# A change to a kernel

A Trainium2 kernel in Tile. Each change is traced through the code before it is run; then its result is given, and at the end why.

## The inputs

From the reference program:

~~~python
D_MODEL = 1024
BATCH = 1
SEQ = 2048
DEPTH = 1
N_META = 16
MIX_WIDTH = D_MODEL
POOL_WIDTH = MIX_WIDTH // 2
POOL_WINDOWS = (2, 4, 8, 16)
POOL_GROUPS = len(POOL_WINDOWS)
POOL_GROUP_DIM = POOL_WIDTH // POOL_GROUPS
ATTN_WIDTH = MIX_WIDTH - POOL_WIDTH
N_HEADS = 4
V_DIM = ATTN_WIDTH // N_HEADS
QK_DIM = V_DIM // 2
QK_COLS = N_HEADS * 2 * QK_DIM
IN_COLS = POOL_WIDTH + 2 * QK_COLS + ATTN_WIDTH
D_FF = 2816
CONV_WIDTH = 3
Q_BLOCK = 128
EPS = 1e-6
kernel_name = "hymba_pool_diffattn_convglu"
_drawn_inputs = setup_inputs
def setup_inputs(seed: int = 0) -> dict:
    key = jax.random.key(seed)
    ks = jax.random.split(key, 20)
    f32 = jnp.float32
    nrm = lambda k, shape, s: (jax.random.normal(k, shape, f32) * s)
    Dp = DEPTH
    return {
        "x": nrm(ks[0], (BATCH, SEQ, D_MODEL), 1.0),
        "meta_tokens": nrm(ks[1], (N_META, D_MODEL), 1.0),
        "norm_mix_g": 1.0 + nrm(ks[2], (Dp, D_MODEL), 0.02),
        "w_in": nrm(ks[3], (Dp, D_MODEL, IN_COLS), D_MODEL ** -0.5),
        "w_pool": nrm(ks[4], (Dp, POOL_GROUPS, POOL_GROUP_DIM, POOL_GROUP_DIM), POOL_GROUP_DIM ** -0.5),
        "b_pool": nrm(ks[5], (Dp, POOL_GROUPS, POOL_GROUP_DIM), 0.02),
        "pool_scale": 1.0 + nrm(ks[6], (Dp, POOL_WIDTH), 0.05),
        "q_norm_g": 1.0 + nrm(ks[7], (Dp, QK_DIM), 0.02),
        "k_norm_g": 1.0 + nrm(ks[8], (Dp, QK_DIM), 0.02),
        "lambda_q1": nrm(ks[9], (Dp, QK_DIM), 0.1),
        "lambda_k1": nrm(ks[10], (Dp, QK_DIM), 0.1),
        "lambda_q2": nrm(ks[11], (Dp, QK_DIM), 0.1),
        "lambda_k2": nrm(ks[12], (Dp, QK_DIM), 0.1),
        "subln_g": 1.0 + nrm(ks[13], (Dp, V_DIM), 0.02),
        "w_out": nrm(ks[14], (Dp, MIX_WIDTH, D_MODEL), MIX_WIDTH ** -0.5),
        "norm_ffn_g": 1.0 + nrm(ks[15], (Dp, D_MODEL), 0.02),
        "w_up": nrm(ks[16], (Dp, D_MODEL, 2 * D_FF), D_MODEL ** -0.5),
        "conv_w": nrm(ks[17], (Dp, CONV_WIDTH, 2 * D_FF), 0.3) + jnp.array([0.0, 0.0, 1.0], f32)[None, :, None],
        "conv_b": nrm(ks[18], (Dp, 2 * D_FF), 0.02),
        "w_down": nrm(ks[19], (Dp, D_FF, D_MODEL), D_FF ** -0.5),
    }
def setup_inputs(seed=0):
    import zlib
    import numpy as np
    out = dict(_drawn_inputs(seed))
    spreads = {}
    factors = {'b_pool': 4.328,
     'q_norm_g': 5.251,
     'k_norm_g': 5.686,
     'lambda_q1': 7.69,
     'lambda_k1': 8.0,
     'subln_g': 5.651,
     'norm_ffn_g': 3.887,
     'conv_b': 4.372,
     'pool_scale': 4.313,
     'lambda_q2': 8.0,
     'lambda_k2': 8.0}
    for name, (base, spread) in spreads.items():
        noise = np.random.default_rng([zlib.crc32(name.encode()), seed]).standard_normal(out[name].shape)
        drawn = base * np.exp(spread * noise) if base else spread * noise
        out[name] = __import__('jax').numpy.asarray(drawn.astype(out[name].dtype))
    for name, factor in factors.items():
        out[name] = (out[name] * factor).astype(out[name].dtype)
    return out
~~~

## The kernel

This version passes the check below. Parts that the changes do not touch are left out, as marked.

~~~python
from contextlib import ExitStack
import concourse.bass as bass
import concourse.tile as tile
from concourse import mybir
from concourse.masks import make_identity
from concourse._compat import with_exitstack
F32 = mybir.dt.float32
F32R = mybir.dt.float32r
BF16 = mybir.dt.bfloat16
AF = mybir.ActivationFunctionType
ALU = mybir.AluOpType
AX = mybir.AxisListType
PSUM = bass.MemoryType.PSUM
P = 128
D = 1024
KC = D // P
NX = 2048
NM = 16
L = NX + NM
NB = NX // P
H = 4
DH = 64
FF = 2816
NF = FF // P
EPS = 1e-6
WINDOWS = (2, 4, 8, 16)
LAM_INIT = 0.2
# ... lines 28 to 35 stand in the diff
    tc: tile.TileContext,
    x, meta, norm_mix_g, w_in, w_pool, b_pool, pool_scale, q_norm_g, k_norm_g,
    lq1, lk1, lq2, lk2, subln_g, w_out, norm_ffn_g, w_up, conv_w, conv_b, w_down, out,
):
    nc = tc.nc
    nc.scalar.preload_act_table_set("natural_log_exp_and_others")
    x2 = x[0]
    out2 = out[0]
# ... lines 44 to 51 stand in the diff
    make_identity(nc, ident)
    ident_bf = const.tile([P, P], BF16, name="ident_bf")
    nc.vector.tensor_copy(ident_bf, ident)
    mask_f = const.tile([P, P], F32, name="mask_f")
    nc.gpsimd.memset(mask_f, 0.0)
    nc.gpsimd.affine_select(
        out=mask_f, in_=mask_f, pattern=[[-1, P]], compare_op=ALU.is_ge,
        fill=NEG, base=0, channel_multiplier=1,
    )
    mask_bf = const.tile([P, P], BF16, name="mask_bf")
    nc.vector.tensor_copy(mask_bf, mask_f)
# ... lines 63 to 71 left out
    nc.vector.tensor_scalar(qgain, qgain, DH ** -0.5, None, ALU.mult)
    sub_g = const.tile([P, 1], F32, name="sub_g")
    nc.sync.dma_start(sub_g, subln_g.rearrange("o d -> d o"))
    nc.vector.tensor_scalar(sub_g, sub_g, 1.0 - LAM_INIT, None, ALU.mult)
    bp = const.tile([P, 4], F32, name="bp")
    nc.sync.dma_start(bp, b_pool[0].rearrange("g p -> p g"))
    psc = const.tile([P, 4], F32, name="psc")
    nc.sync.dma_start(psc, pool_scale[0].rearrange("(g p) -> p g", p=P))
    lamv = const.tile([P, 4, DH], F32, name="lamv")
    for i, t in enumerate((lq1, lk1, lq2, lk2)):
        nc.sync.dma_start(lamv[:, i, :], t[0].partition_broadcast(P))
    lamp = const.tile([P, 2, DH], F32, name="lamp")
    nc.vector.tensor_tensor(lamp, lamv[:, 0::2, :], lamv[:, 1::2, :], ALU.mult)
    lams = const.tile([P, 2], F32, name="lams")
    nc.vector.tensor_reduce(lams, lamp, AX.X, ALU.add)
# ... lines 87 to 89 left out
    nc.vector.tensor_tensor(lamrow[:, 1:2], lams[:, 1:2], lams[:, 0:1], ALU.subtract)
    nc.vector.tensor_scalar(lamrow[:, 1:2], lamrow[:, 1:2], LAM_INIT, None, ALU.subtract)
    def rsqrt_small(pool, ms, shape, tag):
# ... lines 93 to 99 left out
        nc.vector.scalar_tensor_tensor(t, y, -0.5, y, ALU.mult, ALU.mult)
        nc.vector.tensor_tensor(t, t, ms, ALU.mult)
        nc.vector.scalar_tensor_tensor(r, t, 1.5, y, ALU.add, ALU.mult)
        return r
    def rms_rows(pool, h, T, tag):
        ss = pool.tile([P, 1], F32, name=f"{tag}_ss")[:T]
        junk = pool.tile([P, D], BF16, name=f"{tag}_junk", bufs=1)[:T]
        nc.scalar.activation(junk, h, AF.Square, accum_out=ss)
        nc.vector.tensor_scalar(ss, ss, 1.0 / D, EPS, ALU.mult, ALU.add)
        return rsqrt_small(pool, ss, [P, 1], tag)
    def split(src, hi, lo):
        nc.scalar.copy(hi, src)
        nc.vector.tensor_tensor(lo, src, hi.bitcast(F32), ALU.subtract)
    def transpose_split(ps_pool, n, T, hi, lo):
        for half in range(2):
            pt = ps_pool.tile([P, 4, P], F32, name="pt")
            for j in range(4):
                kc = half * 4 + j
                nc.tensor.transpose(pt[:, j, :T], n[:T, kc * P:(kc + 1) * P], ident[:T, :T])
            split(pt[:, :, :T], hi[:, half * 4:half * 4 + 4, :T], lo[:, half * 4:half * 4 + 4, :T])
    def mm3(ps, pairs):
        n = len(pairs)
        for i, (a_hi, a_lo, b_hi, b_lo) in enumerate(pairs):
            nc.tensor.matmul(ps, a_hi, b_hi, start=(i == 0), stop=False)
            nc.tensor.matmul(ps, a_hi, b_lo, start=False, stop=False)
            nc.tensor.matmul(ps, a_lo, b_hi, start=False, stop=(i == n - 1))
    LEFT = dict(side="left", reuse_waits="tile")
    RIGHT = dict(side="right", reuse_waits="tile")
    kv = [tc.alloc_tile_pool(name="kv0", bufs=1, **RIGHT), None]
    wip = tc.alloc_tile_pool(name="wip", bufs=1, **RIGHT)
    inp = tc.alloc_tile_pool(name="inp", bufs=2, **RIGHT)
    nrm = tc.alloc_tile_pool(name="nrm", bufs=2, **RIGHT)
    sml = ctx.enter_context(tc.tile_pool(name="sml", bufs=3, **LEFT))
    def load_w(h):
        whi, wlo = [], []
        src = w_in[0, :, 512:2048].rearrange("k (a c) -> k a c", a=3)[:, :, h * P:(h + 1) * P]
        for kc in range(KC):
            raw = wip.tile([P, 3 * P], F32, name="wraw", bufs=2)
            hi = wip.tile([P, 3 * P], F32R, name=f"whi{kc}")
            lo = wip.tile([P, 3 * P], F32R, name=f"wlo{kc}")
            nc.sync.dma_start(raw.rearrange("p (a c) -> p a c", a=3), src[kc * P:(kc + 1) * P])
            split(raw, hi, lo)
            whi.append(hi)
            wlo.append(lo)
        return whi, wlo
    def block(b):
        return (NM, 0) if b < 0 else (P, NM + b * P)
    def norm_block(b, ptr, g_row):
        T, pos = block(b)
        h = nrm.tile([P, D], F32, name="h", bufs=3)
        nc.sync.dma_start(h[:T], meta if b < 0 else x2[b * P:(b + 1) * P, :])
        r = rms_rows(nrm, h[:T], T, "n1")
        n = nrm.tile([P, D], F32, name="n")
        nc.vector.scalar_tensor_tensor(n[:T], h[:T], r, g_row[:T], ALU.mult, ALU.mult)
        if b % 2:
            nT = inp.tile([P, 2, KC, P], F32R, name="nT")
        else:
            nT = nrm.tile([P, 2, KC, P], F32R, name="nTa")
        transpose_split(ptr, n, T, nT[:, 0], nT[:, 1])
        nc.sync.dma_start(
            nT_d[:, :, :, pos:pos + T].rearrange("a k p t -> p (a k) t"),
            nT[:, :, :, :T].rearrange("p a k t -> p (a k) t").bitcast(F32))
        return nT
    def qkv_block(h, b, nT, whi, wlo, ppm, ptr):
        T, pos = block(b)
        ps = ppm.tile([P, 512], F32, name="pm")
        mm3(ps[:T, :3 * P], [(nT[:, 0, kc, :T], nT[:, 1, kc, :T], whi[kc], wlo[kc]) for kc in range(KC)])
        sq = inp.tile([P, 2 * P], F32, name="sq", bufs=1)
        nc.scalar.activation(sq[:T], ps[:T, :2 * P], AF.Square)
        ss = sml.tile([P, 4], F32, name="ssq")[:T]
        nc.vector.tensor_reduce(ss, sq[:T].rearrange("p (a d) -> p a d", d=DH), AX.X, ALU.add)
        nc.vector.tensor_scalar(ss, ss, 1.0 / DH, EPS, ALU.mult, ALU.add)
        vt = inp.tile([P, 2, P], F32R, name="vt")
        split(ps[:T, 2 * P:3 * P], vt[:T, 0], vt[:T, 1])
        nc.sync.dma_start(v_d[h][pos:pos + T], vt[:T].bitcast(F32))
        r2 = rsqrt_small(sml, ss, [P, 4], "qk")
        qn = inp.tile([P, 2 * P], F32, name="qn")
        nc.vector.tensor_tensor(
            qn[:T].rearrange("p (a d) -> p a d", d=DH),
            ps[:T, :2 * P].rearrange("p (a d) -> p a d", d=DH),
            r2.unsqueeze(2).broadcast_to([T, 4, DH]),
            ALU.mult,
        )
        return qn
    def qk_store(h, b, qn, ptr):
        T, pos = block(b)
        pt = ptr.tile([P, 4, P], F32, name="pt")
        qT = inp.tile([P, 2, 2, P], F32R, name="qT")
        for g, gain in enumerate((qgain, kgain)):
            nc.tensor.transpose(pt[:, g, :T], qn[:T, g * P:(g + 1) * P], ident[:T, :T])
            nc.scalar.activation(qT[:, 0, g, :T], pt[:, g, :T], AF.Copy, scale=gain)
            nc.vector.scalar_tensor_tensor(
                qT[:, 1, g, :T], pt[:, g, :T], gain, qT[:, 0, g, :T].bitcast(F32),
                ALU.mult, ALU.subtract,
            )
        nc.sync.dma_start(
            qk_d[h][:, :, :, pos:pos + T].rearrange("a s p t -> p (a s) t"),
            qT[:, :, :, :T].rearrange("p a s t -> p (a s) t").bitcast(F32),
        )
    def alloc_kv(h):
        pool = kv[h % 2]
        ks = pool.tile([P, 2, L], F32R, name=f"ks{h % 2}")
        vs = pool.tile([P, NB, 2, P], F32R, name=f"vs{h % 2}")
        vm = pool.tile([NM, 2, P], F32R, name=f"vm{h % 2}")
        return ks, vs, vm
    def load_kv(h, part, tiles):
        ks, vs, vm = tiles
        t0, t1 = (0 if part == 0 else NM + part * 512), NM + (part + 1) * 512
        for a in range(2):
            nc.sync.dma_start(
                ks[a * DH:(a + 1) * DH, :, t0:t1].bitcast(F32),
                qk_d[h][a, 1, :, t0:t1].rearrange("(c d) t -> d c t", c=2),
            )
        if part == 0:
            nc.sync.dma_start(vm.bitcast(F32), v_d[h][0:NM])
# ... lines 215 to 223 stand in the diff
        nc.sync.dma_start(g_row, norm_mix_g[0].partition_broadcast(P))
# ... lines 225 to 298 stand in the diff
            if b + 2 < NB:
                nTs.append(norm_block(b + 2, ptr, g_row))
            un = u_block(b, nT)
            if last is not None:
                qk_store(0, *last, ptr)
            if b % 4 == 0 and b > 0:
# ... lines 305 to 338 stand in the diff
        o = ap.tile([P, QP], F32, name="o")[:, :N]
        nc.scalar.copy(o, o_ps)
        sq = ap.tile([P, QP], F32, name="osq", bufs=1)[:, :N]
        nc.scalar.activation(sq, o, AF.Square)
        ms = ptr.tile([P, 512], F32, name="pt")[:, :N]
        nc.tensor.matmul(ms, ones_m, sq, start=True, stop=True)
        y = ap.tile([P, QP], F32, name="oy", bufs=1)[:, :N]
        t = ap.tile([P, QP], F32, name="osq", bufs=1)[:, :N]
        nc.scalar.activation(y, ms, AF.Ln, bias=eps_t)
        nc.scalar.activation(y, y, AF.Exp, scale=-0.5)
        nc.gpsimd.tensor_tensor(t, y, y, ALU.mult)
        nc.vector.scalar_tensor_tensor(t, ms, EPS, t, ALU.add, ALU.mult)
        nc.gpsimd.tensor_scalar(t, t, -0.5, 1.5, ALU.mult, ALU.add)
        nc.gpsimd.tensor_tensor(y, y, t, ALU.mult)
        nc.vector.scalar_tensor_tensor(o, o, sub_g, y, ALU.mult, ALU.mult)
        oh = ap.tile([P, 2, QP], F32R, name="oh")
        nc.scalar.copy(oh[:, 0, :N], o)
        nc.gpsimd.tensor_tensor(oh[:, 1, :N], o, oh[:, 0, :N].bitcast(F32), ALU.subtract)
        for dst, sl in stores:
            nc.sync.dma_start(dst, oh[:, :, sl].bitcast(F32))
    def load_q(h, n):
        qs = ap.tile([P, 2, 2, QP], F32R, name="qs")
        p0 = NM + n * QP
        for r in range(2):
            for a in range(2):
                nc.sync.dma_start(
                    qs[r * DH:(r + 1) * DH, :, a, :].bitcast(F32),
                    qk_d[h][a, 0, :, p0:p0 + QP].rearrange("(c d) t -> d c t", c=2),
                )
        return qs
    def scores(qs, n, ks, res):
        for ib in range(2):
# ... lines 371 to 376 left out
            pt = [ap.tile([P, L], F32, name="p1", bufs=P1_BUFS), ap.tile([P, L], F32, name="p2", bufs=P2_BUFS)]
            for c in range(2):
                for ch in range(npc):
                    k0, k1 = cuts[ch:ch + 2]
                    s_ps = pps.tile([P, 512], F32, name="s_ps")
                    src = s_ps[:, :k1 - k0]
                    diag = ch == npc - 1
                    for a in range(2):
                        nc.tensor.matmul(
                            src, qs[:, c, a, ib * P:(ib + 1) * P], ks[:, c, k0:k1],
                            start=(a == 0), stop=(a == 1 and not diag))
                    if diag:
                        nc.tensor.matmul(
                            s_ps[:, k1 - k0 - P:k1 - k0], ident_bf, mask_bf, start=False, stop=True)
                    nc.vector.tensor_reduce(nm[:, c, ch:ch + 1], src, AX.X, ALU.max, negate=True)
                    nc.scalar.activation(
                        pt[c][:, k0:k1], src, AF.Exp, bias=nm[:, c, ch:ch + 1],
                        accum_out=ls[:, c, ch:ch + 1])
                    yield 0.85e-3 * (k1 - k0)
            rr = sml.tile([P, 2], F32, name="rr")
            if npc == 1:
                nc.vector.reciprocal(rr, ls[:, :, 0])
                nc.vector.tensor_tensor(rr, rr, lamrow, ALU.mult)
                fac = rr.unsqueeze(2)
            else:
# ... lines 402 to 404 left out
                nc.vector.tensor_tensor(
                    fac, mn.unsqueeze(2).broadcast_to([P, 2, npc]), nm, ALU.subtract)
                nc.scalar.activation(fac, fac, AF.Exp)
                nc.vector.tensor_tensor(ls, fac, ls, ALU.mult)
                nc.vector.tensor_reduce(rr, ls, AX.X, ALU.add)
                nc.vector.reciprocal(rr, rr)
                nc.vector.tensor_tensor(rr, rr, lamrow, ALU.mult)
                nc.vector.tensor_tensor(fac, fac, rr.unsqueeze(2).broadcast_to([P, 2, npc]), ALU.mult)
            for ch in range(npc):
                k0, k1 = cuts[ch:ch + 2]
                a1 = pt[0][:, k0:k1]
                nc.scalar.activation(a1, a1, AF.Copy, scale=fac[:, 0, ch:ch + 1])
                nc.vector.scalar_tensor_tensor(
                    a1, pt[1][:, k0:k1], fac[:, 1, ch:ch + 1], a1, ALU.mult, ALU.add)
            res.append(pt[0])
    def values(h, n, a, vs, vm):
        o_ps = ppo.tile([P, 512], F32, name="o_ps")[:, :QP]
        def pv(vhi, vlo, at, q0, first, last):
            dst = o_ps[:, q0:]
            nc.tensor.matmul(dst, vhi, at[0], start=first, stop=False)
            nc.tensor.matmul(dst, vhi, at[1], start=False, stop=False)
            nc.tensor.matmul(dst, vlo, at[0], start=False, stop=last)
        pt = ptr.tile([P, 512], F32, name="pt")
        for ib in range(2):
            nc.tensor.transpose(pt[:NM, ib * P:(ib + 1) * P], a[ib][:, 0:NM], ident)
# ... lines 430 to 435 stand in the diff
            for jj in range(2):
                j = 2 * m + jj
                for ib in range(2):
                    if j > 2 * n + ib:
                        continue
                    off = jj * QP + (ib if m < n or jj == 0 else 0) * P
                    nc.tensor.transpose(
# ... lines 443 to 458 stand in the diff
    HEAD = sum(SC) + sum(VL)
    def weave(first, first_total, second, second_total):
        done_a = done_b = 0.0
        a_live = b_live = True
        while a_live or b_live:
            if a_live and (not b_live or done_a <= done_b):
                w = next(first, None)
                a_live = w is not None
                done_a += (w or 0) / first_total
            else:
                w = next(second, None)
                b_live = w is not None
                done_b += (w or 0) / second_total
            if w is not None:
                yield w
    carry = []
    def attend(h, ks, vs, vm):
        qs = load_q(h, 0)
        for n in range(NP):
# ... lines 478 to 480 left out
            if carry:
                va, tot = carry.pop()
                yield from weave(sc, SC[n], va, tot)
            else:
                yield from sc
            carry.append((values(h, n, a, vs, vm), VL[n]))
            qs = nxt
            if n == 0:
                yield None
    def project(h, out):
        whi, wlo = wcur
        tiles = alloc_kv(h)
        last = None
        for b in range(-1, NB):
            T, pos = block(b)
            nT = inp.tile([P, 2, KC, P], F32R, name="nT")
            nc.sync.dma_start(
                nT[:, :, :, :T].rearrange("p a k t -> p (a k) t").bitcast(F32),
                nT_d[:, :, :, pos:pos + T].rearrange("a k p t -> p (a k) t"))
            qn = qkv_block(h, b, nT, whi, wlo, ppm, ptr)
            if last is not None:
                qk_store(h, *last, ptr)
# ... lines 503 to 505 left out
            yield 1
        qk_store(h, *last, ptr)
        load_kv(h, 3, tiles)
        out.append(tiles)
        if h + 1 < H:
            out.append(load_w(h + 1))
    def meta_queries(op):
# ... lines 513 to 515 left out
        for h in range(H):
            nc.sync.dma_start(vm_all[:, :, h, :].bitcast(F32), v_d[h][0:NM])
            for r in range(2):
                rows = slice(r * DH, (r + 1) * DH)
# ... lines 520 to 525 left out
        sm_ps = pps.tile([P, 512], F32, name="s_ps")
# ... lines 527 to 532 left out
        nc.vector.tensor_tensor(
            s8v, sm_ps[:NM, 0:128].rearrange("p (a t) -> p a t", t=NM),
            mask_f[:NM, 0:NM].unsqueeze(1).broadcast_to([NM, 8, NM]), ALU.add)
        sm_m = op.tile([NM, 8], F32, name="sm_m", bufs=1)
        nc.vector.tensor_reduce(sm_m, s8v, AX.X, ALU.max)
        nc.vector.tensor_tensor(s8v, s8v, sm_m.unsqueeze(2).broadcast_to([NM, 8, NM]), ALU.subtract)
        nc.scalar.activation(s8v, s8v, AF.Exp)
        nc.vector.tensor_reduce(sm_m, s8v, AX.X, ALU.add)
        nc.vector.reciprocal(sm_m, sm_m)
        nc.vector.tensor_tensor(
            sm_m.rearrange("p (h c) -> p h c", c=2), sm_m.rearrange("p (h c) -> p h c", c=2),
            lamrow[:NM].unsqueeze(1).broadcast_to([NM, H, 2]), ALU.mult)
        nc.vector.tensor_tensor(s8v, s8v, sm_m.unsqueeze(2).broadcast_to([NM, 8, NM]), ALU.mult)
        am = op.tile([NM, H, NM], F32, name="am", bufs=1)
        s8p = s8v.rearrange("p (h c) t -> p h c t", c=2)
        nc.vector.tensor_tensor(am, s8p[:, :, 0], s8p[:, :, 1], ALU.add)
        pt = ptr.tile([P, 512], F32, name="pt")
        for h in range(H):
            nc.tensor.transpose(pt[:NM, h * NM:(h + 1) * NM], am[:, h], ident[:NM, :NM])
        amh = op.tile([NM, 2, H, NM], F32R, name="amh", bufs=1)
        split(pt[:NM, 0:H * NM].rearrange("p (h t) -> p h t", t=NM), amh[:, 0], amh[:, 1])
        om_ps = ptr.tile([P, 512], F32, name="pt")
        for h in range(H):
            mm3(om_ps[:, h * NM:(h + 1) * NM], [
# ... lines 557 to 563 stand in the diff
        done_m = done_s = 0.0
        live = side is not None
        for w in main:
            done_m += (w or 0) / main_total
            while live and done_s * lead <= done_m:
                w = next(side, None)
                live = w is not None
                done_s += (w or 0) / side_total
        while live:
            live = next(side, None) is not None
    cur = kv0
    for h in range(H):
        if h < H - 1:
            nxt = []
            drive(attend(h, *cur), HEAD, project(h + 1, nxt), NB + 1, LEAD)
            cur = nxt[0]
            wcur = nxt[-1]
        else:
            main = attend(h, *cur)
            while next(main) is not None:
                pass
# ... lines 585 to 611 stand in the diff
    NBK = 3
    TB = 342
    NIN = NBK * TB + 2
    TOK = 1024
# ... lines 616 to 627 stand in the diff
            raw, w_up[0, :, ch * P:(ch + 1) * P].rearrange("(k p) f -> p k f", p=P))
        wh = uwp.tile([P, KC, P], F32R, name="uwh")
# ... lines 630 to 655 stand in the diff
            nc.vector.scalar_tensor_tensor(xt[:T], xt[:T], r, g_row[:T], ALU.mult, ALU.mult)
# ... lines 657 to 678 stand in the diff
            tc.tile_pool(name="fs", bufs=1, **RIGHT) as sp, \
            tc.tile_pool(name="fg", bufs=3, **RIGHT) as gp, \
            tc.tile_pool(name="fpu", bufs=2, space=PSUM, reuse_waits="tile") as ppu, \
            tc.tile_pool(name="fpd", bufs=2, space=PSUM, reuse_waits="tile") as ppd:
        craw = cp.tile([2 * NF, 4, P], F32, name="craw")
        for t in range(3):
            nc.sync.dma_start(craw[:, t, :], conv_w[0, t].rearrange("(c p) -> c p", p=P))
        nc.sync.dma_start(craw[:, 3, :], conv_b[0].rearrange("(c p) -> c p", p=P))
        cw = cp.tile([P, 4, 2 * NF], F32, name="cw")
        pt = ppd.tile([P, 512], F32, name="pd")
        for t in range(4):
# ... lines 690 to 696 stand in the diff
            def up(j):
                cc = []
                for part in range(2):
                    ch = part * NF + j
                    wh, wl = up0.pop(0) if up0 else load_up(ch)
                    ps = ppu.tile([P, NBK, 512], F32, name="pu")
                    for kc in range(KC):
# ... lines 704 to 710 stand in the diff
                    nc.scalar.activation(
                        c, ps[:, :, 2:TB + 2], AF.Identity, bias=cw[:, 3, ch:ch + 1], scale=cw[:, 2, ch:ch + 1])
                    for t in (1, 0):
                        nc.vector.scalar_tensor_tensor(
                            c, ps[:, :, t:TB + t], cw[:, t, ch:ch + 1], c, ALU.mult, ALU.add)
                    cc.append(c)
                nc.scalar.activation(cc[0], cc[0], AF.Silu)
                nc.vector.tensor_tensor(cc[0], cc[0], cc[1], ALU.mult)
                g = gp.tile([P, 2, NBK, TB], F32R, name="g")
                split(cc[0], g[:, 0], g[:, 1])
                raw = wp.tile([P, D], F32, name="draw")
                nc.sync.dma_start(raw, w_down[0, j * P:(j + 1) * P, :])
                dh = wp.tile([P, D], F32R, name="dwh", bufs=3)
# ... lines 724 to 730 stand in the diff
                        cs = slice(hf * 512, (hf + 1) * 512)
# ... lines 732 to 745 stand in the diff
        'lambda_q1', 'lambda_k1', 'lambda_q2', 'lambda_k2', 'subln_g', 'w_out', 'norm_ffn_g',
        'w_up', 'conv_w', 'conv_b', 'w_down']
_OUTS = [((1, 2048, 1024), 'float32')]
def kernel(**inputs):
    import numpy as _np
    import concourse.bacc as _bacc
    import concourse.tile as _tile
    from concourse import mybir as _mybir
    from concourse.bass_utils import run_bass_kernel_spmd as _run
    nc = _bacc.Bacc("TRN2", target_bir_lowering=False, num_devices=1)
    arrays, args = {}, []
    for name in _INS:
        a = _np.ascontiguousarray(inputs[name])
        arrays[f"in_{name}_dram"] = a
        args.append(nc.dram_tensor(f"in_{name}_dram", a.shape, _mybir.dt.from_np(a.dtype), kind="ExternalInput").ap())
    for i, (shape, dtype) in enumerate(_OUTS):
        dt = _mybir.dt.from_np(_np.dtype(dtype))
        args.append(nc.dram_tensor(f"out_{i}_dram", shape, dt, kind="ExternalOutput").ap())
# ... lines 764 to 767 left out
~~~

## The check

Each version is built for the chip and then run in the instruction-level simulator with its race detector on. The run must end, and the outputs must be finite and agree with the reference within bounds. A version can fail by a data race, a semaphore race, a deadlock, NaN or inf, wrong values, a read of memory that it has not written, or a refusal by the build. The simulator fills memory that was never written with NaN and refuses most reads of bytes that still belong to an earlier tile. Tile gives a tile its slot at its first write; tiles of one tag take their slots in the order in which the code first writes them, while other ready work may be reordered; a deadlock over slots is found when the kernel is built.

## Change 1, to the kernel above

~~~diff
--- before.py
+++ after.py
@@ -28,8 +28,11 @@
 NEG = -1.0e30
 P1_BUFS = 4
 P2_BUFS = 2
-AT_BUFS = 2
+AT_BUFS = 3
+PV_LAG = 1
 LEAD = 0.85
+LEAD3 = 0.9
+GROUPS = (0, 1, 2, 3)
 @with_exitstack
 def layer_kernel(
     ctx: ExitStack,
@@ -44,8 +47,9 @@
     nT_d = tc.dram_tile([2, KC, P, L], F32, name="nT_d")
     qk_d = [tc.dram_tile([2, 2, P, L], F32, name=f"qk_d{h}") for h in range(H)]
     v_d = [tc.dram_tile([L, 2, P], F32, name=f"v_d{h}") for h in range(H)]
-    mix_d = tc.dram_tile([2, KC, P, L], F32, name="mix_d")
-    n2_d = tc.dram_tile([2, KC, P, L], F32, name="n2_d")
+    mix_d = tc.dram_tile([2, 2, 4, P, L], F32, name="mix_d")
+    n2_d = tc.dram_tile([KC, P, L], F32, name="n2_d")
+    h1_d = tc.dram_tile([L, D], F32, name="h1_d")
     h2_d = tc.dram_tile([NX, D], F32, name="h2_d")
     const = ctx.enter_context(tc.tile_pool(name="const", bufs=1))
     ident = const.tile([P, P], F32, name="ident")
@@ -215,9 +219,72 @@
         nc.sync.dma_start(
             vs[:, 4 * part:4 * part + 4].bitcast(F32),
             v_d[h][NM + part * 512:t1].rearrange("(b p) a e -> p b a e", p=P))
+    class Mixer:
+        def __init__(self, pool, groups, width, eng):
+            self.pool, self.groups, self.width, self.G = pool, groups, NM + width, len(groups)
+            self.eng = eng
+            n, g0 = self.G, groups[0]
+            self.whi, self.wlo = [], []
+            for kc in range(KC):
+                raw = pool.tile([P, n * P], F32, name="uraw")
+                nc.sync.dma_start(raw, w_in[0, kc * P:(kc + 1) * P, g0 * P:(g0 + n) * P])
+                hi = pool.tile([P, n * P], F32R, name=f"uhi{kc}", bufs=1)
+                lo = pool.tile([P, n * P], F32R, name=f"ulo{kc}", bufs=1)
+                split(raw, hi, lo)
+                self.whi.append(hi)
+                self.wlo.append(lo)
+            praw = pool.tile([P, n, P], F32, name="praw", bufs=1)
+            nc.sync.dma_start(praw, w_pool[0, g0:g0 + n].rearrange("g c d -> c g d"))
+            self.phi = pool.tile([P, n, P], F32R, name="phi", bufs=1)
+            self.plo = pool.tile([P, n, P], F32R, name="plo", bufs=1)
+            split(praw, self.phi, self.plo)
+            self.cnt = pool.tile([P, n, NM], F32, name="cnt", bufs=1)
+            for t in range(NM):
+                nc.gpsimd.memset(self.cnt[:, :, t:t + 1], 1.0 / (t + 1))
+            for i, g in enumerate(groups):
+                nc.gpsimd.memset(self.cnt[:, i, WINDOWS[g] - 1:], 1.0 / WINDOWS[g])
+        def next_tile(self, prev, end):
+            uT = self.pool.tile([P, self.G, self.width], F32, name="uT")
+            if prev is None:
+                nc.gpsimd.memset(uT[:, :, 0:NM], 0.0)
+            else:
+                nc.gpsimd.tensor_copy(uT[:, :, 0:NM], prev[:, :, end - NM:end])
+            return uT
+        def pool_block(self, first, i, uT, n, p0, ppm):
+            g = self.groups[i]
+            w = WINDOWS[g]
+            end = NM + n
+            s = uT[:, i]
+            step = 1
+            while step < w:
+                s2 = self.pool.tile([P, self.width], F32, name="ps")
+                self.eng.tensor_tensor(
+                    s2[:, 2 * step - 1:end], s[:, 2 * step - 1:end], s[:, step - 1:end - step], ALU.add)
+                s = s2
+                step *= 2
+            yield
+            d = self.pool.tile([P, self.width], F32, name="pd")
+            nc.vector.scalar_tensor_tensor(
+                d[:, NM:end], s[:, NM:end], 1.0 / w, uT[:, i, NM:end], ALU.mult, ALU.subtract)
+            if first:
+                nc.vector.tensor_tensor(d[:, NM:2 * NM], s[:, NM:2 * NM], self.cnt[:, i], ALU.mult)
+                nc.vector.tensor_tensor(d[:, NM:2 * NM], d[:, NM:2 * NM], uT[:, i, NM:2 * NM], ALU.subtract)
+            dhl = self.pool.tile([P, 2, self.width], F32R, name="pdhl")
+            nc.scalar.copy(dhl[:, 0, NM:end], d[:, NM:end])
+            self.eng.tensor_tensor(dhl[:, 1, NM:end], d[:, NM:end], dhl[:, 0, NM:end].bitcast(F32), ALU.subtract)
+            yield
+            ps = ppm.tile([P, 512], F32, name="pm")[:, :n]
+            mm3(ps, [(self.phi[:, i], self.plo[:, i], dhl[:, 0, NM:end], dhl[:, 1, NM:end])])
+            y = self.pool.tile([P, self.width], F32, name="py")[:, :n]
+            nc.vector.tensor_scalar(y, ps, bp[:, g:g + 1], psc[:, g:g + 1], ALU.add, ALU.mult)
+            yh = self.pool.tile([P, 2, self.width], F32R, name="pyh")[:, :, :n]
+            nc.scalar.copy(yh[:, 0], y)
+            yield
+            self.eng.tensor_tensor(yh[:, 1], y, yh[:, 0].bitcast(F32), ALU.subtract)
+            nc.sync.dma_start(
+                mix_d[0, :, g, :, p0:p0 + n].rearrange("a p t -> p a t"), yh.bitcast(F32))
     upl = tc.alloc_tile_pool(name="upl", bufs=2, **RIGHT)
     GT = 2 * P
-    GW = NM + NM + GT
     with tc.tile_pool(name="apm", bufs=4, space=PSUM, reuse_waits="tile") as ppm, \
             tc.tile_pool(name="aptr", bufs=4, space=PSUM, reuse_waits="tile") as ptr:
         g_row = nrm.tile([P, D], F32, name="g_row", bufs=1)
@@ -225,74 +292,31 @@
         nTs = [norm_block(-1, ptr, g_row)]
         wcur = load_w(0)
         nTs.append(norm_block(0, ptr, g_row))
-        uhi, ulo = [], []
-        for kc in range(KC):
-            raw = upl.tile([P, 512], F32, name="uraw")
-            nc.sync.dma_start(raw, w_in[0, kc * P:(kc + 1) * P, 0:512])
-            hi = upl.tile([P, 512], F32R, name=f"uhi{kc}", bufs=1)
-            lo = upl.tile([P, 512], F32R, name=f"ulo{kc}", bufs=1)
-            split(raw, hi, lo)
-            uhi.append(hi)
-            ulo.append(lo)
-        praw = upl.tile([P, 4, P], F32, name="praw", bufs=1)
-        nc.sync.dma_start(praw, w_pool[0].rearrange("g c d -> c g d"))
-        phi = upl.tile([P, 4, P], F32R, name="phi", bufs=1)
-        plo = upl.tile([P, 4, P], F32R, name="plo", bufs=1)
-        split(praw, phi, plo)
-        cnt = upl.tile([P, 4, NM], F32, name="cnt", bufs=1)
-        for t in range(NM):
-            nc.vector.memset(cnt[:, :, t:t + 1], 1.0 / (t + 1))
-        for g, w in enumerate(WINDOWS):
-            nc.vector.memset(cnt[:, g, w - 1:], 1.0 / w)
+        mixer = Mixer(upl, GROUPS, NM + GT, nc.vector)
+        NA = len(GROUPS)
         def u_block(b, nT):
             T, pos = block(b)
-            ps = ppm.tile([P, 512], F32, name="pm")
-            mm3(ps[:T], [(nT[:, 0, kc, :T], nT[:, 1, kc, :T], uhi[kc], ulo[kc]) for kc in range(KC)])
-            un = upl.tile([P, 512], F32, name="un")
+            ps = ppm.tile([P, 512], F32, name="pm")[:, :NA * P]
+            mm3(ps[:T], [
+                (nT[:, 0, kc, :T], nT[:, 1, kc, :T], mixer.whi[kc], mixer.wlo[kc]) for kc in range(KC)])
+            un = upl.tile([P, NA * P], F32, name="un")
             nc.scalar.copy(un[:T], ps[:T])
             return un
         def u_transpose(b, un, uT):
             T, pos = block(b)
-            pt = ptr.tile([P, 4, P], F32, name="pt")
-            for g in range(4):
+            pt = ptr.tile([P, 4, P], F32, name="pt")[:, :NA]
+            for g in range(NA):
                 nc.tensor.transpose(pt[:, g, :T], un[:T, g * P:(g + 1) * P], ident[:T, :T])
-            off = NM if b < 0 else 2 * NM + (b % 2) * P
+            off = NM if b < 0 else NM + (NM if b < 2 else 0) + (b % 2) * P
             nc.scalar.copy(uT[:, :, off:off + T], pt[:, :, :T])
-        def mix(first, g, uT):
-            w = WINDOWS[g]
-            c0 = NM if first else 2 * NM
-            s = uT[:, g]
-            lo = c0 - NM
-            step = 1
-            while step < w:
-                s2 = upl.tile([P, GW], F32, name="ps")
-                nc.vector.tensor_tensor(
-                    s2[:, lo + 2 * step - 1:], s[:, lo + 2 * step - 1:], s[:, lo + step - 1:GW - step], ALU.add)
-                s = s2
-                step *= 2
-            d = upl.tile([P, GW], F32, name="pd", bufs=1)
-            nc.vector.scalar_tensor_tensor(
-                d[:, c0:], s[:, c0:], 1.0 / w, uT[:, g, c0:], ALU.mult, ALU.subtract)
-            if first:
-                nc.vector.tensor_tensor(d[:, NM:2 * NM], s[:, NM:2 * NM], cnt[:, g], ALU.mult)
-                nc.vector.tensor_tensor(d[:, NM:2 * NM], d[:, NM:2 * NM], uT[:, g, NM:2 * NM], ALU.subtract)
-            dhl = upl.tile([P, 2, GW], F32R, name="pdhl")
-            split(d[:, c0:], dhl[:, 0, c0:], dhl[:, 1, c0:])
-            return dhl
-        def finish(first, g, p0, dhl):
-            c0 = NM if first else 2 * NM
-            ps = ppm.tile([P, 512], F32, name="pm")[:, :GW - c0]
-            mm3(ps, [(phi[:, g], plo[:, g], dhl[:, 0, c0:], dhl[:, 1, c0:])])
-            y = upl.tile([P, GW], F32, name="py", bufs=1)[:, c0:]
-            nc.vector.tensor_scalar(y, ps, bp[:, g:g + 1], psc[:, g:g + 1], ALU.add, ALU.mult)
-            yh = upl.tile([P, 2, GW], F32R, name="pyh")[:, :, c0:]
-            split(y, yh[:, 0], yh[:, 1])
-            nc.sync.dma_start(
-                mix_d[:, g, :, p0:p0 + GW - c0].rearrange("a p t -> p a t"), yh.bitcast(F32))
         kv0 = alloc_kv(0)
         last = None
         uT = None
         todo = []
+        def advance(n):
+            for t in todo[:n]:
+                if next(t, 0) == 0:
+                    todo.remove(t)
         for b in range(-1, NB):
             nT = nTs.pop(0)
             qn = qkv_block(0, b, nT, *wcur, ppm, ptr)
@@ -305,34 +329,26 @@
                 load_kv(0, b // 4 - 1, kv0)
             last = (b, qn)
             if b < 0 or (b % 2 == 0 and b > 0):
-                prev, uT = uT, upl.tile([P, 4, GW], F32, name="uT")
-                if prev is None:
-                    nc.vector.memset(uT[:, :, 0:NM], 0.0)
-                else:
-                    nc.vector.tensor_copy(uT[:, :, NM:2 * NM], prev[:, :, GT + NM:])
-            for _ in range(2):
-                if todo:
-                    todo.pop(0)()
+                uT = mixer.next_tile(uT, NM + GT + (NM if b == 2 else 0))
+            advance(2)
             u_transpose(b, un, uT)
             if b >= 0 and b % 2 == 1:
                 first = b == 1
                 p0 = 0 if first else NM + (b - 1) * P
-                for g in range(4):
-                    def work(first=first, g=g, p0=p0, uT=uT):
-                        finish(first, g, p0, mix(first, g, uT))
-                    todo.append(work)
+                for i in range(NA):
+                    todo.append(mixer.pool_block(first, i, uT, GT + (NM if first else 0), p0, ppm))
         qk_store(0, *last, ptr)
         load_kv(0, 3, kv0)
-        for work in todo:
-            work()
+        while todo:
+            advance(2)
         wcur = load_w(1)
     upl.release()
     nrm.release()
     kv[1] = tc.alloc_tile_pool(name="kv1", bufs=1, **LEFT)
     ap = tc.alloc_tile_pool(name="ap", bufs=2, **LEFT)
-    pps = tc.alloc_tile_pool(name="aps", bufs=3, space=PSUM, reuse_waits="tile")
     ptr = tc.alloc_tile_pool(name="aptr2", bufs=2, space=PSUM, reuse_waits="tile")
     ppm = tc.alloc_tile_pool(name="apm2", bufs=2, space=PSUM, reuse_waits="tile")
+    pps = tc.alloc_tile_pool(name="aps", bufs=3, space=PSUM, reuse_waits="tile")
     ppo = tc.alloc_tile_pool(name="apo", bufs=1, space=PSUM, reuse_waits="tile")
     QP = 2 * P
     def subln(o_ps, N, stores):
@@ -430,6 +446,14 @@
         atm = ap.tile([P, 2, 512], F32R, name="at", bufs=AT_BUFS)[:NM, :, :QP]
         split(pt[:NM, :QP], atm[:, 0], atm[:, 1])
         pv(vm[:, 0], vm[:, 1], (atm[:, 0], atm[:, 1]), 0, True, False)
+        late = []
+        def products(m, at):
+            for jj in range(2):
+                j = 2 * m + jj
+                q0 = 0 if m < n or jj == 0 else P
+                sl = slice(jj * QP, (jj + 1) * QP - q0)
+                pv(vs[:, j, 0], vs[:, j, 1], (at[:, 0, sl], at[:, 1, sl]), q0, False,
+                   m == n and jj == 1)
         for m in range(n + 1):
             pt = ptr.tile([P, 512], F32, name="pt")
             width = 512 if m < n else 3 * P
@@ -443,16 +467,15 @@
                         pt[:, off:off + P], a[ib][:, NM + j * P:NM + (j + 1) * P], ident)
             at = ap.tile([P, 2, 512], F32R, name="at", bufs=AT_BUFS)
             split(pt[:, :width], at[:, 0, :width], at[:, 1, :width])
-            for jj in range(2):
-                j = 2 * m + jj
-                q0 = 0 if m < n or jj == 0 else P
-                sl = slice(jj * QP, (jj + 1) * QP - q0)
-                pv(vs[:, j, 0], vs[:, j, 1], (at[:, 0, sl], at[:, 1, sl]), q0, False,
-                   m == n and jj == 1)
+            late.append((m, at))
+            if len(late) > PV_LAG:
+                products(*late.pop(0))
             yield 1.1
+        for m, at in late:
+            products(m, at)
         p0 = NM + n * QP
         subln(o_ps, QP, [
-            (mix_d[:, 4 + h, :, p0:p0 + QP].rearrange("a p t -> p a t"), slice(0, QP))])
+            (mix_d[1, :, h, :, p0:p0 + QP].rearrange("a p t -> p a t"), slice(0, QP))])
     NP = NB // 2
     SC = [0.85e-3 * sum(2 * (NM + P * (2 * n + ib + 1)) for ib in range(2)) for n in range(NP)]
     VL = [1.1 * (n + 1) for n in range(NP)]
@@ -557,7 +580,7 @@
                 (vm_all[:, 0, h], vm_all[:, 1, h], amh[:, 0, h], amh[:, 1, h])
             ])
         subln(om_ps[:, :H * NM], H * NM, [
-            (mix_d[:, 4 + h, :, 0:NM].rearrange("a p t -> p a t"), slice(h * NM, (h + 1) * NM))
+            (mix_d[1, :, h, :, 0:NM].rearrange("a p t -> p a t"), slice(h * NM, (h + 1) * NM))
             for h in range(H)
         ])
     def drive(main, main_total, side, side_total, lead):
@@ -585,27 +608,50 @@
             inp.release()
             wip.release()
             kv[0].release()
+            mqp = tc.alloc_tile_pool(name="mqp", bufs=1, **RIGHT)
+            meta_queries(mqp)
+            mqp.release()
             owp = tc.alloc_tile_pool(name="owp", bufs=1, **RIGHT)
-            usp = tc.alloc_tile_pool(name="usp", bufs=1, **RIGHT)
-            meta_queries(usp)
+            osp = tc.alloc_tile_pool(name="osp", bufs=2, **RIGHT)
             ohi = [owp.tile([P, D], F32R, name=f"ohi{kc}") for kc in range(KC)]
             olo = [owp.tile([P, D], F32R, name=f"olo{kc}") for kc in range(KC)]
-            def out_weights():
-                for kc in range(KC):
-                    for hf in range(2):
-                        cs = slice(hf * 512, (hf + 1) * 512)
-                        raw = usp.tile([P, 512], F32, name="oraw", bufs=2)
-                        nc.sync.dma_start(raw, w_out[0, kc * P:(kc + 1) * P, cs])
-                        split(raw, ohi[kc][:, cs], olo[kc][:, cs])
-                        yield 1
-            drive(main, HEAD, out_weights(), 2 * KC, 1.0)
+            def out_weights(kc):
+                for hf in range(2):
+                    cs = slice(hf * 512, (hf + 1) * 512)
+                    raw = osp.tile([P, 512], F32, name="oraw")
+                    nc.sync.dma_start(raw, w_out[0, kc * P:(kc + 1) * P, cs])
+                    split(raw, ohi[kc][:, cs], olo[kc][:, cs])
+            def out_half(b, k0, base):
+                T, pos = block(b)
+                mt = osp.tile([P, 2, 4, P], F32R, name="mt")
+                nc.sync.dma_start(
+                    mt[:, :, :, :T].rearrange("p a k t -> p (a k) t").bitcast(F32),
+                    mix_d[k0 // 4, :, :, :, pos:pos + T].rearrange("a k p t -> p (a k) t"))
+                xt = osp.tile([P, D], F32, name="xt", bufs=3)
+                nc.sync.dma_start(xt[:T], base)
+                for hf in range(2):
+                    cs = slice(hf * 512, (hf + 1) * 512)
+                    ps = ppm.tile([P, 512], F32, name="pm")[:T]
+                    mm3(ps, [
+                        (mt[:, 0, k, :T], mt[:, 1, k, :T], ohi[k0 + k][:, cs], olo[k0 + k][:, cs])
+                        for k in range(4)])
+                    nc.vector.tensor_tensor(xt[:T, cs], ps, xt[:T, cs], ALU.add)
+                return xt
+            def out_first():
+                for kc in range(4):
+                    out_weights(kc)
+                for b in range(-1, NB):
+                    T, pos = block(b)
+                    xt = out_half(b, 0, meta if b < 0 else x2[b * P:(b + 1) * P, :])
+                    nc.sync.dma_start(h1_d[pos:pos + T, :], xt[:T])
+                    if b >= NB - 8 and b % 2 == 0:
+                        out_weights(4 + (b - NB + 8) // 2)
+                    yield 1
+            drive(main, HEAD, out_first(), NB + 1, LEAD3)
     for va, _ in carry:
         for _ in va:
             pass
-    usp.release()
     ppo.release()
-    ppm.release()
-    ptr.release()
     pps.release()
     ap.release()
     kv[1].release()
@@ -616,12 +662,6 @@
     GD = 2
     fnp = tc.alloc_tile_pool(name="fnp", bufs=1, **LEFT)
     uwp = tc.alloc_tile_pool(name="uwp", bufs=2, **LEFT)
-    def load_n2(half, kc):
-        c0 = NM - 4 + half * TOK
-        nT = fnp.tile([P, 2, NIN], F32R, name=f"fnT{kc}")
-        nc.sync.dma_start(
-            nT.bitcast(F32), n2_d[:, kc, :, c0:c0 + NIN].rearrange("a p t -> p a t"))
-        return nT
     def load_up(ch):
         raw = uwp.tile([P, KC, P], F32, name="uraw")
         nc.sync.dma_start(
@@ -630,26 +670,13 @@
         wl = uwp.tile([P, KC, P], F32R, name="uwl")
         split(raw, wh, wl)
         return wh, wl
-    with tc.tile_pool(name="os", bufs=2, **LEFT) as sp, \
-            tc.tile_pool(name="opt", bufs=4, space=PSUM, reuse_waits="tile") as ptr, \
-            tc.tile_pool(name="opm", bufs=4, space=PSUM, reuse_waits="tile") as ppm:
+    fnT = [fnp.tile([P, 2, 4, NIN], F32R, name=f"fnT{q}") for q in range(2)]
+    with tc.tile_pool(name="os", bufs=2, **LEFT) as sp:
         g_row = sp.tile([P, D], F32, name="g2_row", bufs=1)
         nc.sync.dma_start(g_row, norm_ffn_g[0].partition_broadcast(P))
         def out_block(b):
             T, pos = block(b)
-            mt = sp.tile([P, 2, KC, P], F32R, name="mt")
-            nc.sync.dma_start(
-                mt[:, :, :, :T].rearrange("p a k t -> p (a k) t").bitcast(F32),
-                mix_d[:, :, :, pos:pos + T].rearrange("a k p t -> p (a k) t"))
-            xt = sp.tile([P, D], F32, name="xt", bufs=3)
-            nc.sync.dma_start(xt[:T], meta if b < 0 else x2[b * P:(b + 1) * P, :])
-            for hf in range(2):
-                cs = slice(hf * 512, (hf + 1) * 512)
-                ps = ppm.tile([P, 512], F32, name="opm")[:T]
-                mm3(ps, [
-                    (mt[:, 0, kc, :T], mt[:, 1, kc, :T], ohi[kc][:, cs], olo[kc][:, cs]) for kc in range(KC)
-                ])
-                nc.vector.tensor_tensor(xt[:T, cs], ps, xt[:T, cs], ALU.add)
+            xt = out_half(b, 4, h1_d[pos:pos + T, :])
             if b >= 0:
                 nc.sync.dma_start(h2_d[b * P:(b + 1) * P, :], xt)
             r = rms_rows(sml, xt[:T], T, "n2")
@@ -657,22 +684,33 @@
             return xt
         def out_finish(b, n):
             T, pos = block(b)
-            nT = sp.tile([P, 2, KC, P], F32R, name="n2T", bufs=1)
-            transpose_split(ptr, n, T, nT[:, 0], nT[:, 1])
-            nc.sync.dma_start(
-                n2_d[:, :, :, pos:pos + T].rearrange("a k p t -> p (a k) t"),
-                nT[:, :, :, :T].rearrange("p a k t -> p (a k) t").bitcast(F32))
+            if b >= 7:
+                n2T = sp.tile([P, KC, P], F32, name="n2T")
+            for q in range(2):
+                pt = ptr.tile([P, 512], F32, name="pt").rearrange("p (j t) -> p j t", t=P)
+                for j in range(4):
+                    kc = q * 4 + j
+                    nc.tensor.transpose(pt[:, j, :T], n[:T, kc * P:(kc + 1) * P], ident[:T, :T])
+                if b < 8:
+                    t0 = max(0, pos - (NM - 4))
+                    src = pt[:, :, T - 4:T] if b < 0 else pt
+                    cols = slice(t0, t0 + (4 if b < 0 else T))
+                    split(src, fnT[q][:, 0, :, cols], fnT[q][:, 1, :, cols])
+                if b >= 7:
+                    nc.scalar.copy(n2T[:, q * 4:q * 4 + 4], pt)
+            if b >= 7:
+                nc.sync.dma_start(n2_d[:, :, pos:pos + T].rearrange("k p t -> p k t"), n2T)
         last = None
-        nT0 = []
         for b in range(-1, NB):
             n = out_block(b)
             if last is not None:
                 out_finish(*last)
             last = (b, n)
-            if b >= 8:
-                nT0.append(load_n2(0, b - 8))
         out_finish(*last)
         up0 = [load_up(0), load_up(NF)]
+    ppm.release()
+    ptr.release()
+    osp.release()
     owp.release()
     with tc.tile_pool(name="fc", bufs=1, **RIGHT) as cp, \
             tc.tile_pool(name="fw", bufs=2, **RIGHT) as wp, \
@@ -690,7 +728,15 @@
             nc.tensor.transpose(pt[:, t * P:t * P + 2 * NF], craw[:, t, :], ident[:2 * NF, :2 * NF])
         nc.vector.tensor_copy(cw, pt.rearrange("p (t c) -> p t c", t=4)[:, :, :2 * NF])
         for half in range(2):
-            nT = nT0 if half == 0 else [load_n2(1, kc) for kc in range(KC)]
+            if half == 1:
+                fnT = [fnp.tile([P, 2, 4, NIN], F32R, name=f"fnT{q}") for q in range(2)]
+                c0 = NM - 4 + TOK
+                for kc in range(KC):
+                    for c in range(0, NIN, NIN // 2):
+                        cs = slice(c, c + NIN // 2)
+                        raw = cp.tile([P, NIN // 2], F32, name="nraw", bufs=2)
+                        nc.sync.dma_start(raw, n2_d[kc, :, c0 + c:c0 + c + NIN // 2])
+                        split(raw, fnT[kc // 4][:, 0, kc % 4, cs], fnT[kc // 4][:, 1, kc % 4, cs])
             acc = [cp.tile([P, D], F32, name=f"acc{b}") for b in range(8)]
             for b in range(8):
                 nc.sync.dma_start(acc[b], h2_d[half * TOK + b * P:half * TOK + (b + 1) * P, :])
@@ -704,7 +750,7 @@
                         for wt, a in ((wh, 0), (wh, 1), (wl, 0)):
                             for bk in range(NBK):
                                 nc.tensor.matmul(
-                                    ps[:, bk, :TB + 2], wt[:, kc], nT[kc][:, a, bk * TB:bk * TB + TB + 2],
+                                    ps[:, bk, :TB + 2], wt[:, kc], fnT[kc // 4][:, a, kc % 4, bk * TB:bk * TB + TB + 2],
                                     start=(kc == 0 and a == 0 and wt is wh),
                                     stop=(kc == KC - 1 and wt is wl))
                     c = sp.tile([P, NBK, TB], F32, name=f"c{part}", bufs=2)
@@ -724,7 +770,7 @@
                 dl = wp.tile([P, D], F32R, name="dwl", bufs=3)
                 split(raw, dh, dl)
                 return g.rearrange("p a b t -> p a (b t)"), dh, dl
-            def down(grp):
+            def down(grp, end=False):
                 for b in range(8):
                     tk = slice(2 + b * P, 2 + (b + 1) * P)
                     for hf in range(2):
@@ -732,14 +778,19 @@
                         ps = ppd.tile([P, 512], F32, name="pd")
                         mm3(ps, [(g[:, 0, tk], g[:, 1, tk], dh[:, cs], dl[:, cs]) for g, dh, dl in grp])
                         nc.vector.tensor_tensor(acc[b][:, cs], ps, acc[b][:, cs], ALU.add)
+                        if end:
+                            r0 = half * TOK + b * P
+                            nc.sync.dma_start(out2[r0:r0 + P, cs], acc[b][:, cs])
             grp = []
             for j in range(NF):
                 grp.append(up(j))
-                if len(grp) == GD:
-                    down(grp)
-                    grp = []
-            for b in range(8):
-                nc.sync.dma_start(out2[half * TOK + b * P:half * TOK + (b + 1) * P, :], acc[b])
+                if len(grp) == 2 and j < 2:
+                    down(grp[:1])
+                    grp = grp[1:]
+                if len(grp) == GD + 1:
+                    down(grp[:GD])
+                    grp = grp[GD:]
+            down(grp, True)
     uwp.release()
     fnp.release()
 _INS = ['x', 'meta_tokens', 'norm_mix_g', 'w_in', 'w_pool', 'b_pool', 'pool_scale', 'q_norm_g', 'k_norm_g',
~~~

### Trace

1. The diff, in order.
- Constants: `AT_BUFS` 3, `PV_LAG`, `LEAD3`, `GROUPS`.
- DRAM: `mix_d` becomes [2,2,4,P,L], `n2_d` loses its hi/lo dim, `h1_d` is new.
- `Mixer`: weights, `uT`, and the pooling work as generators. `pd` and `py` go from one buffer to the pool's two.
- Block loop: `next_tile`, `advance(2)` in place of two full `work()` calls, new `uT` offsets.
- PSUM pools are reordered (ptr 2, ppm 2, pps 3, ppo 1).
- `values`: products lag one step.
- Last head: `mqp`, then `owp`/`osp`, with `out_first` adding the pooled half through `h1_d`.
- Out phase: `fnT` is filled from PSUM for b < 8, `n2_d` for b >= 7.
- FFN: half 1 reloads `fnT` through `nraw`; `down` is regrouped with stores at the end.

2. Are the `uT` columns right? b=-1 writes 16..32, b=0 32..160, b=1 160..288. At b=2 `next_tile(uT, 288)` copies 272..288 into 0..16; b=2 then goes to 16..144 and b=3 to 144..272. At b=4 the end is 272. The first block has n=272 and p0=0; the next has n=256 and p0=272. For w=16 the last sum is valid from column 15, and reads start at 16. The values are right and every byte read is written.

3. How fast does `advance` empty `todo`? `pool_block` has three `yield`s, so each generator needs four `next` calls. `for t in todo[:n]` gives one call to each of two generators per b. Two generators therefore finish every four blocks, while four are appended every two. Call the groups A, B, C, D with the index of the `uT` tile they read: U0 (b=-1..1), U1 (2,3), U2 (4,5), U3 (6,7), U4 (8,9), U5 (10,11).
- A0,B0: b=2..5. C0,D0: b=6..9. A1,B1: b=10..13.
- C1,D1: stage 1 at b=14, stage 2 at b=15, stage 3 after the loop. A2 and later come wholly after the loop.

4. `uT` comes from `upl` with `bufs=2`. U2 is first written at b=4, while C0 and D0, the readers of U0, are issued at b=6,7. Is that already a cycle? C0 and D0 read U0, `ps` and `pd`, and no `pt` tile. The `pdhl` of A0 is freed by its matmul at b=4. Other ready work may be reordered, so they can run ahead. U0 is freed and U2 gets its slot. No cycle here.

5. U3 needs U1 freed, so d of C1 and D1 must run. Their `pd` slots free when the `pdhl` of A1,B1 are written; those need the matmuls of C0,D0 (stage 3, b=8). The `pm` tiles of b=8 depend on `norm_block(8)`, issued at b=6 before `u_transpose(6)`. That works, so U1 is freed and U3 proceeds.

6. U4 needs U2 or U3 freed. For U2, d of C2 and D2 must run, since `nc.vector.scalar_tensor_tensor(d[:, NM:end], ..., uT[:, i, NM:end], ...)` reads it.
- `pd` has 2 slots, so d of C2 needs the `pd` of A2 or B2 freed, hence the `dhl` of A2 or B2 written.
- `pdhl` has 2 slots, so `dhl` of A2 needs that of C1 or D1 freed, hence the matmul in `ps = ppm.tile([P, 512], F32, name="pm")` of C1 or D1.
- That `pm` tile is first written after the loop in code order, so after the `pm` tiles of qkv(14) and qkv(15). qkv(14) reads nT(14), from `norm_block(14)`, issued at b=12.

7. Can `norm_block(14)` obtain its `pt` tiles? `aptr` has four slots. `u_transpose` fills a `pt` and releases it only after `nc.scalar.copy(uT[:, :, off:off + T], pt[:, :, :T])`. With U4 unavailable, the tiles of b=8 and b=9 stay held. U5 comes after U4 in the tag's order, so the tiles of b=10 and b=11 stay held too. That is four of four. The `pt` tiles of `norm_block(14)` follow that of `u_transpose(11)` in code order, so they have no slot.

8. The loop closes: `pt` slots → copy into U4 → release of U2 → d of C2,D2 → `pdhl` → `pm` of C1/D1 → qkv(14) → `norm_block(14)` → `pt` slot. Does U3 offer a way out? Its readers A3..D3 come later still on the same tags. Does reordering help? Every link is a data dependency or the fixed first-write order of one tag. If some `pt` were kept from b=8..11 by an earlier stall, progress would stop sooner, not later. The final `while todo: advance(2)` lies behind the same `pm` order.

9. Space, by the visible tiles, for the left and right sides together. Phase A: kv0 33920, wip 27648, inp 25600, nrm 43328, upl 72704, const and sml about 7424, sum about 210624 against about 212,800. The FFN phase sums to about 211424, with `nraw` adding 4160. Some const and sml lines are left out, but the printed tiles fit.

10. `values`: the live `at` tiles are m and m-1, plus `atm`, with three slots. The product of m is issued at m+1 or in the tail loop, and the start flag stays on the meta matmul. This is sound.

11. Out phase: `out_weights` fills 0..3 first, then 4..7 at b=8,10,12,14, before `out_half(b, 4, ...)`. `h1_d` is written for all positions before it is read. `fnT` columns run 0..4 for b=-1, 4..132 for b=0, 900..1028 for b=7. `n2_d` holds 912..2064 and half 1 reads 1036..2064. PSUM releases are last-in first-out, then 6+2 banks.

12. FFN: `down` takes g0, (g1,g2), ..., (g19,g20), then g21 with `end`. At most three are live, matching `gp` bufs=3. Nothing is lost.

13. Weighing: values, indices and space close. The slot cycle of steps 6 to 8 does not depend on timing, and slots are resolved when the kernel is built, so it is expected to be met first, as a deadlock. The remaining doubt is the exact freedom of the slot allocator.

Verdict before the run: it deadlocks (chance of passing: 12 in 100).

### Result

The version deadlocked.

~~~text
DeadlockException: Deadlock detected!
Tile wraw_3001 (needed by I-3004, InstDMACopy from kernel.py::144) is waiting for a slot of tag 'wraw' (without tag= or offset=, a tile's tag is its name) of pool 'wip' (bufs=2); all of that tag's slots are held by wraw_2989, wraw_2995.
Tile whi0_2990 (needed by I-2993, InstTensorCopy from kernel.py::115) is waiting for a slot of tag 'whi0' (without tag= or offset=, a tile's tag is its name) of pool 'wip' (bufs=1); all of that tag's slots are held by whi0_180.
Tile whi1_2996 (needed by I-2999, InstTensorCopy from kernel.py::115) is waiting for a slot of tag 'whi1' (without tag= or offset=, a tile's tag is its name) of pool 'wip' (bufs=1); all of that tag's slots are held by whi1_186.
Tile uT_1606 (needed by I-1629, InstTensorCopy from kernel.py::311) is waiting for a slot of tag 'uT' (without tag= or offset=, a tile's tag is its name) of pool 'upl' (bufs=2); all of that tag's slots are held by uT_1071, uT_1333.
Tile pt_2075 (needed by I-2076, InstMatmult from kernel.py::122) is waiting for a slot of tag 'pt' (without tag= or offset=, a tile's tag is its name) of pool 'aptr' (bufs=4); all of that tag's slots are held by pt_1624, pt_1748, pt_1876, pt_2006.
Tile pdhl_2517 (needed by I-2518, InstTensorCopy from kernel.py::273) is waiting for a slot of tag 'pdhl' (without tag= or offset=, a tile's tag is its name) of pool 'upl' (bufs=2); all of that tag's slots are held by pdhl_2463, pdhl_2468.
Tile ps_2553 (needed by I-2554, InstTensorTensor from kernel.py::261) is waiting for a slot of tag 'ps' (without tag= or offset=, a tile's tag is its name) of pool 'upl' (bufs=2); all of that tag's slots are held by ps_2549, ps_2551.
Tile pd_2559 (needed by I-2560, InstTensorScalarPtr from kernel.py::267) is waiting for a slot of tag 'pd' (without tag= or offset=, a tile's tag is its name) of pool 'upl' (bufs=2); all of that tag's slots are held by pd_2515, pd_2520.
[cut]
~~~

## Trying a fix

Steps 3 to 8 found it. `uT_1606` is U4, `uT_1071` and `uT_1333` are U2 and U3; `pt_2075` is `norm_block(14)`'s, behind four held `pt` tiles. `pdhl_2517` is A2's, behind C1,D1. The single `advance(2)` per block would have to retire two generators in each block, four for each `uT` tile.

~~~diff
--- before.py
+++ after.py
@@ -331,5 +331,6 @@
             if b < 0 or (b % 2 == 0 and b > 0):
                 uT = mixer.next_tile(uT, NM + GT + (NM if b == 2 else 0))
-            advance(2)
+            for _ in range(4):
+                advance(2)
             u_transpose(b, un, uT)
             if b >= 0 and b % 2 == 1:
~~~

Four rounds finish both generators in each block, so A and B end at the even block, C and D at the odd one, before the write that reuses their `uT` slot. C and D still share two `ps` slots, which needs C's `d` to run ahead of D's sums, as reordering allows. No tile is added. Later phases, hidden so far, close by the printed counts, though left-out lines leave some doubt. Chance of passing: 83 in 100.

The patched version passed the check.

The pass confirms that finishing two generators per block clears the slot cycle, that C and D can share two `ps` slots, and that the check finds no second fault in the later phases; the patched version was not run on a chip. The patch cures the fault. It gives up spreading a generator's stages over several blocks, though the pair still alternates stage by stage. The final `while todo:` loop needs no mending.

## Why change 1 failed

The deciding rule comes from the task's statement of the check: tiles of one tag are first written in the order in which the code writes them, and a deadlock over slots is found when the kernel is built. Reordering of ready work cannot break a cycle made of such orders and data dependencies.

Before the change, `todo.pop(0)()` ran twice per block and each call did a whole job. The four jobs on one `uT` tile were therefore issued in full before the write that reuses its slot.

On a chip. The build stops while the instructions are being ordered, so no program exists and nothing reaches a chip.

The trace in hindsight. Steps 3 to 8 decided it. Step 3's count of four `next` calls and two finished generators per four blocks holds, as do the `pd` and `pdhl` links of step 6 and the "four of four" of step 7. The doubt about the allocator's freedom is settled. Step 9's "about 7424" for const and sml rests partly on left-out lines. The patched version leaves those allocations unchanged and passes, so the space doubt is settled too, as are the values in steps 2 and 10 to 12 within the check.

To carry over. When whole jobs are split into generators advanced a few calls per iteration, compare the calls needed per iteration (yields plus one, times jobs appended) with the calls made. If a backlog grows, follow the oldest input tile it still reads through the slot counts and the written order of each shared tag.
